# A change to a kernel

A Trainium2 kernel in raw Bass. Each change is traced through the code before it is run; then its result is given, and at the end why.

## The inputs

From the reference program:

~~~python
D_MODEL = 1024
BATCH = 1
SEQ = 256
DEPTH = 1
DEC_BATCH = 8
DEC_SEQ = 1
PAST_LEN = 256
PAGE_SIZE = 128
HEAD_DIM = 64
N_HEADS = D_MODEL // HEAD_DIM
ATTN_WIDTH = N_HEADS * HEAD_DIM
ROT_DIM = HEAD_DIM // 4
ROPE_THETA = 500000.0
MOBA_BLOCK = 256
MOBA_TOPK = 3
Q_CHUNK = 64
SSM_HEAD_DIM = 64
SSM_WIDTH = D_MODEL
SSM_HEADS = SSM_WIDTH // SSM_HEAD_DIM
SSM_GROUPS = 2
D_STATE = 128
CONV_W = 4
SSD_CHUNK = 128
CONV_DIM = SSM_WIDTH + 2 * SSM_GROUPS * D_STATE
MIX_WIDTH = ATTN_WIDTH + SSM_WIDTH
IN_COLS = 3 * ATTN_WIDTH + SSM_WIDTH + CONV_DIM + SSM_HEADS
PEER_HEADS = 8
PEER_NKEYS = 128
PEER_EXPERTS = PEER_NKEYS * PEER_NKEYS
PEER_QDIM = 256
PEER_TOPK = 16
PEER_CHUNK = 256
EPS = 1e-6
NEG_INF = -1e30
kernel_name = 'hybrid_moba_ssd_peer_step'
~~~

The reference program's inputs, by name, type and shape:

~~~text
x_prompt: float32 [1, 256, 1024]
x_sample: float32 [8, 1, 1024]
cache_k: float32 [1, 20, 128, 16, 64]
cache_v: float32 [1, 20, 128, 16, 64]
page_table: int32 [8, 2]
state_conv: float32 [1, 8, 3, 1536]
state_ssm: float32 [1, 8, 16, 64, 128]
g_mix: float32 [1, 1024]
w_in: float32 [1, 1024, 5648]
conv_w: float32 [1, 4, 1536]
conv_b: float32 [1, 1536]
dt_bias: float32 [1, 16]
a_log: float32 [1, 16]
d_skip: float32 [1, 16]
g_attn: float32 [1, 1024]
g_ssd: float32 [1, 1024]
w_out: float32 [1, 2048, 1024]
g_ffn: float32 [1, 1024]
peer_wq: float32 [1, 1024, 2048]
peer_keys: float32 [1, 8, 2, 128, 128]
peer_u: float32 [1, 16384, 1024]
peer_v: float32 [1, 16384, 1024]
g_final: float32 [1024]
~~~

## The kernel

This version passes the check below. Parts that the changes do not touch are left out, as marked.

~~~python
import math
from contextlib import ExitStack
import numpy as np
import concourse.bass as bass
from concourse import mybir
ALU = mybir.AluOpType
ACT = mybir.ActivationFunctionType
F32 = mybir.dt.float32
F32R = mybir.dt.float32r
BF16 = mybir.dt.bfloat16
U32 = mybir.dt.uint32
I32 = mybir.dt.int32
AX_X = mybir.AxisListType.X
P = 128
D = 1024
KD = D // P
TP = 256
NB = 8
NT = TP + NB
TT = TP // P
TILES = TT + 1
HD = 64
NH = 16
PAST = 256
PAGE = 128
NPG = PAST // PAGE
ROT = HD // 4
GROUPS = 2
CONV_W = 4
CONV_CH = 12
# ... lines 31 to 33 left out
PROJ = 4 * KD + CONV_CH
MIXC = 2 * KD
PH = 8
NKEY = 128
TOPK = 16
RING = 4
HS, NS = 4, 6
N_IN, N_OUT, N_Q = PROJ, KD * MIXC // KD, 2 * PH
EPS = 1e-6
SCALE = HD ** -0.5
NEG = -1e30
GRP = 4
NG = NKEY // GRP
PIECE = 4 * P
RAW = 8
# ... lines 49 to 55 stand in the diff
C_SWAP = C_LAST
C_HM = C_CM + P
C_SB = C_HM + NH
C_ALL = C_SB + NB
(P_GMIX, P_CW, P_CB, P_DSK, P_GAT, P_GSSD, P_GFFN, P_GFIN, P_DTB, P_ALOG) = np.cumsum(
    [0, KD, CONV_CH * CONV_W, CONV_CH, KD, KD, KD, KD, KD, 1]).tolist()
P_ALL = P_ALOG + 1
def constants():
# ... lines 64 to 66 left out
    half = ROT // 2
# ... lines 68 to 90 left out
def build(nc, t):
    ctx = ExitStack()
    with ctx:
        def sb(name, shape, dt=F32, where=ctx):
            return where.enter_context(nc.sbuf_tensor(name, shape, dt))
        def ps(name, where, shape=(P, 512)):
            return where.enter_context(nc.psum_tensor(name, list(shape), F32))
        stage_sems = []
        def sem(name):
            stage_sems.append(nc.alloc_semaphore(name=name))
            return stage_sems[-1]
# ... lines 102 to 108 left out
        par = sb("par", [P, P_ALL])
        ring = sb("ring", [P, RING, KD, P])
        res = sb("res", [P, KD, NT])
        rffn = sb("rffn", [P, NT])
        ig = sb("ig", [P, 3, NT])
        ident = cst[:, C_ID:C_ID + P]
        ones = cst[:, C_ONE:C_ONE + P]
# ... lines 116 to 120 left out
            def link(*ins):
                for x in ins:
                    x.then_inc(s, 1)
                n[0] += len(ins)
                eng.wait_ge(s, n[0])
# ... lines 126 to 128 left out
            def link(*ins):
                for x in ins:
                    x.then_inc(s, 1)
                n[0] += len(ins)
                eng.wait_ge(s, base + n[0])
            return link
        def opened(eng, *sems):
            for s in sems:
                eng.sem_inc(s, 1)
# ... lines 138 to 166 left out
        row = sb("row", [NH, 2, TP], where=st)
# ... lines 168 to 176 left out
        def part(flat, at, *shape):
            n = math.prod(shape)
            names = "abcde"[:len(shape)]
            flat = flat[:, at:at + n]
            if len(shape) == 1:
                return flat
            return flat.rearrange(f"p ({' '.join(names)}) -> p {' '.join(names)}", **dict(zip(names[1:], shape[1:])))
# ... lines 184 to 189 left out
        spot = 2 * GROUPS * NB * P
# ... lines 191 to 218 left out
        outs = [0]
        def store(eng, dst, src, n=1):
            outs[0] += n
            return eng.dma_start(dst, src).then_inc(out_done, 16)
# ... lines 223 to 235 left out
        rows, x_turned, bcd, x_copied, xw_ready, d_ready, eb_ready, e_ready, w_ready, hb_ready, h0_copied, h1_done, y_ready, y_done = map(
            sem, ("rows", "x_turned", "bcd", "x_copied", "xw_ready", "d_ready", "eb_ready", "e_ready", "w_ready", "hb_ready",
                  "h0_copied", "h1_done", "y_ready", "y_done"))
# ... lines 239 to 252 left out
        CT = [CONV_CH - 4 + n for n in range(4)] + list(range(KD))
        N_PAGES = 2 * NB * NPG
        with nc.Block() as block:
            @block.sync
            def _(sp):
# ... lines 258 to 272 left out
                def page(n):
# ... lines 274 to 276 left out
                    at = sp.value_load(ptab[0:1, b * NPG + g:b * NPG + g + 1], min_val=0, max_val=t["n_pool"] - 1)
# ... lines 278 to 592 left out
            def _(act):
# ... lines 594 to 603 left out
                def copy(i):
                    at = CT[i] if i < CONV_CH else (Q0, K0, V0, Z0)[(i - CONV_CH) % 4] + (i - CONV_CH) // 4
                    act.wait_ge(ring_used[i % RING], i // RING + 2)
                    nc.scalar.copy(proj[:, at, :], pj[i % 2][:, 0:NT]).then_inc(pj_copied, 1)
# ... lines 608 to 690 left out
                def sample_exps(b):
                    act.wait_ge(max6, b + 1)
                    nc.scalar.activation(p6[:, b], (swb, yb)[b % 2][0:NH, 0:PAST], ACT.Exp, bias=s6[:, 2, b:b + 1], scale=SCALE,
                                         accum_out=s6[:, 3, b:b + 1])
# ... lines 695 to 722 left out
            def _(dve):
# ... lines 724 to 729 left out
                def link(*ins):
                    for x in ins:
                        n = mark(x)
                    dve.wait_ge(own, n)
# ... lines 734 to 792 left out
                for k in range(TT):
                    last = acs[:, (k + 1) * P - 1:(k + 1) * P]
# ... lines 795 to 810 left out
                for k in range(TT):
                    at = k * GROUPS * P
# ... lines 813 to 819 left out
                def head_rows(c):
                    if c:
                        dve.wait_ge(bcd, c)
                    for j in range(2):
                        at = C_ID + 2 * c + j
                        ins = nc.vector.tensor_scalar(row[:, j], acs[:], cst[0:NH, at:at + 1], None, ALU.mult)
                    ins.then_inc(rows, 1)
                def ssd_in(c):
# ... lines 828 to 830 left out
                    for k in range(TT):
                        te = tokh[:, k, 2, 2 * c:2 * c + 2].unsqueeze(2).broadcast_to([P, 2, HD])
                        ins = nc.vector.tensor_tensor(xw[:, k].rearrange("p (j f) -> p j f", j=2),
# ... lines 834 to 836 left out
                    for j in range(2):
                        for k in range(TT):
                            ins = nc.vector.tensor_scalar(dec[:, j, k * P:(k + 1) * P], bcp[:, j * TP + k * P:j * TP + (k + 1) * P],
                                                          tokh[:, k, 0, 2 * c + j:2 * c + j + 1], 0.0, ALU.subtract, ALU.min)
                    ins.then_inc(d_ready, 1)
                def ssd_weights(c):
                    g = c * GROUPS // KD
                    for j in range(2):
# ... lines 845 to 850 left out
                        ins = nc.vector.tensor_tensor(cs[:, j], eb[:, j], proj[:, C0 + g, P:TP], ALU.mult)
                    ins.then_inc(w_ready, 1)
                def ssd_state(c):
                    dve.wait_ge(h0_copied, c + 1)
                    for j in range(2):
                        f = slice(j * HD, (j + 1) * HD)
                        ins = nc.vector.scalar_tensor_tensor(out=h1[:, c, f], in0=h0[:, f], scalar=eb[:, j, P - 1:P],
# ... lines 858 to 860 left out
                def ssd_out(c):
                    dve.wait_ge(y_ready, c + 1)
                    for j in range(2):
                        r = slice(j * HD, (j + 1) * HD)
                        ins = nc.vector.scalar_tensor_tensor(out=mix[r, c + KD, 0:TP], in0=proj[r, c + X0, 0:TP],
# ... lines 866 to 877 left out
                def rope(c, n):
                    at = (Q0, K0)[n] + c
# ... lines 880 to 882 left out
                    first = mark(nc.vector.tensor_tensor(tmp[:, 0], proj[:, at, :], rope_c, ALU.mult))
# ... lines 884 to 887 left out
                def masked(c):
                    at = []
# ... lines 890 to 1005 left out
                for d in range(KD):
                    i = N_IN + 6 + d if d < 6 else N_IN + 2 * d + 1
                    dve.wait_ge(ring_used[i % RING], i // RING + 2)
                    nc.vector.tensor_tensor(res[:, d, :], res[:, d, :], out_bank[d][:, 0:NT], ALU.add).then_inc(res_done, 1)
                dve.wait_ge(res_done, KD)
        st.close()
        recycle()
        N_U = NPIECE // 2
# ... lines 1014 to 1035 stand in the diff
                    return flat
                return flat.rearrange(f"p ({' '.join(names)}) -> p {' '.join(names)}", **dict(zip(names[1:], shape[1:])))
            xn = view(KD, NT)
# ... lines 1039 to 1049 left out
            ab = view(2, TT, PH + 1, TOPK).bitcast(U32)
            abf = view(2, TT, PH + 1, TOPK)
            rs = view(TT, PH + 1)
# ... lines 1053 to 1066 stand in the diff
                "scaled", "sq8_done", "sum8", "var8", "root8", "sumt", "srep_done", "roott"))
            (keys_in, cleared, xn_done, x_split, sm_moved, found_done, exp8, sub8, g_done, back, turned8,
# ... lines 1069 to 1082 stand in the diff
                @block.sync
                def _(sp):
                    sp.dma_start(keys, t["keys"]).then_inc(keys_in, 16)
                    with sp.Fori(base + 1, base + N_Q // RING) as i:
                        load_ring(sp, i)
                    for r in range(RAW):
                        sp.wait_ge(ring_used[r // 2], base + N_Q // RING + 1)
                        sp.dma_start(raw[:, r], t["uv"][r]).then_inc(raw_full[r], 16)
                    for b in range(2):
                        sp.wait_ge(sc_copied[b], 4 * N_Q // RING + 1)
                    for h in range(PH):
                        sp.dma_start(scs2[h * NB:(h + 1) * NB], scs[0:NB, 2 * h:2 * h + 2]).then_inc(sm_moved, 16)
                    def stream(first, end):
                        with sp.Fori(first, end) as i:
                            for r in range(RAW):
                                sp.wait_ge(lo_done, i * RAW + (r - RAW + 1))
                                sp.dma_start(raw[:, r], t["uv"][i * RAW + r]).then_inc(raw_full[r], 16)
                    stream(1, R0 // 4 - 1)
                    sp.wait_ge(g_done, 2)
# ... lines 1102 to 1119 stand in the diff
                    def square_sums():
                        pe.wait_ge(sq8_done, KD)
# ... lines 1122 to 1127 stand in the diff
                        for n in range(TT + 1):
                            of = rffn[0:1, n * P:(n + 1) * P] if n < TT else srep[0:1]
                            mm = nc.tensor.matmul(stb[0:of.shape[1], n:n + 1], of, ones[0:1, 0:1], start=True, stop=True)
                        mm.then_inc(sumt, 1)
                    for i in range(N_Q // RING):
                        for kind, s in order:
# ... lines 1134 to 1141 left out
                            else:
# ... lines 1143 to 1146 left out
                                for k in range(TILES):
                                    n = min(P, NT - k * P)
                                    mm = nc.tensor.matmul(scb[b][0:n, k * P:(k + 1) * P], qst[:, s, k * P:k * P + n],
                                                          keys[:, i * RING + s, :], start=True, stop=True)
                                mm.then_inc(sc_ready[b], 1)
                            if i == 0 and (kind, s) == ("q", 1):
# ... lines 1153 to 1160 stand in the diff
                            r = 2 * j + a
                            pe.wait_ge(hi_done, turn * RAW + (r + 1))
                            for n, (m, x) in enumerate(((0, 0), (0, 1), (1, 0))):
                                if m == 1:
                                    pe.wait_ge(lo_done, turn * RAW + (r + 1))
# ... lines 1166 to 1169 left out
                            mm.then_inc(used, 1)
                    def route(m):
                        if m >= 2:
                            pe.wait_ge(g_kept, m - 1)
                        pe.wait_ge(g_b, m + 1)
                        for j in range(TG):
# ... lines 1176 to 1196 stand in the diff
                        for j in range(4):
                            up(i, j)
                    pe.wait_ge(found_done, 4)
                    pe.wait_ge(g_done, 2)
                    pe.wait_ge(back, 16 * PH)
                    for n in range(3):
                        if n == 2:
                            pe.wait_ge(ig_done, 1)
# ... lines 1205 to 1208 left out
                                            ).then_inc(turned8, 1)
                    for s in range(LATE):
                        up((R0 + s) // 4, (R0 + s) % 4)
# ... lines 1212 to 1225 stand in the diff
                    def high(piece):
                        r = piece % RAW
                        act.wait_ge(raw_full[r], 16 * (piece // RAW) + 16)
                        if piece >= HL:
                            act.wait_ge(used, piece - HL + 1)
                        nc.scalar.copy(hl[:, r % HL, 0], raw[:, r]).then_inc(hi_done, 1)
                    for k in range(KD):
                        nc.scalar.activation(sq8[:, k], res[:, k], ACT.Square).then_inc(sq8_done, 1)
                    for i in range(N_Q // RING):
                        for kind, s in order:
                            b = s % 2
                            if kind == "q":
                                act.wait_ge(ring_used[s], i + (base + 2))
                                act.wait_ge(sc_ready[b], i * 2 + 1)
                                nc.scalar.copy(qst[:, s], qb[s][:, 0:NT]).then_inc(q_copied[s], 1)
# ... lines 1241 to 1246 stand in the diff
                                    nc.scalar.copy(rtok[0:PH * NB, TT:TT + 1], stb[0:PH * NB, TT:TT + 1]).then_inc(roott, 1)
                            else:
                                act.wait_ge(sc_ready[b], i * 2 + (s // 2 + 2))
                                nc.scalar.copy(scp[:, i * RING + s].rearrange("p t n -> p (t n)"), scb[b][:, 0:TP]
                                               ).then_inc(sc_copied[b], 1)
                                nc.scalar.copy(scs[0:NB, i * RING + s, :], scb[b][0:NB, TP:TP + P]).then_inc(sc_copied[b], 1)
# ... lines 1253 to 1255 left out
                    nc.scalar.copy(akey, iota).then_inc(key_laid, 1)
                    def gelu(row):
                        act.wait_ge(used, 2 * row + 2)
                        src, cut = ub[row % 2], TG * min(max(row - R0, 0), NTG)
                        if row == R0:
# ... lines 1261 to 1268 stand in the diff
                    def keep(m):
                        act.wait_ge(g_out, m + 1)
                        nc.scalar.copy(acts[:, R0 + m + 1:NKEY, m * TG:(m + 1) * TG].rearrange("p c t -> p t c"),
                                       rb[m % 2][:].rearrange("p (t c) -> p t c", t=TG)[:, :, R0 + m + 1:NKEY]).then_inc(g_kept, 1)
# ... lines 1273 to 1281 left out
                    def weighted_high(g, n):
                        if g == 0:
                            act.wait_ge(used, N_U)
                            act.wait_ge(g_out, NTG)
                            act.wait_ge(row_done, LATE - 1)
                        else:
                            act.wait_ge(used, g * RAW + (N_U - RAW))
                        nc.scalar.copy(split[:, g % 2, 2 * n], acts[:, g * GRP + n, :]).then_inc(wg_hi, 1)
                    for n in range(GRP):
                        weighted_high(0, n)
                    for g in range(NG):
                        for n in range(RAW):
                            piece = N_U + HL + g * RAW + n
                            if piece < NPIECE:
# ... lines 1296 to 1307 stand in the diff
                        nc.vector.tensor_scalar(xn[:, k], res[:, k], par[:, P_GFFN + k:P_GFFN + k + 1], None, ALU.mult
                                                ).then_inc(scaled, 1)
                    nc.vector.memset(siu[:, :, :, PH], 0).then_inc(cleared, 1)
# ... lines 1311 to 1313 left out
                    for n in range(BR):
                        w = BW // BR
                        nc.vector.tensor_scalar(bkey[:, n, 0:w], iota[:, 0:w], float(n * w), None, ALU.add).then_inc(cleared, 1)
                    dve.wait_ge(cleared, 4 + BR)
                    nc.vector.tensor_copy(tick[:, 1:2], tick[:, 0:1]).then_inc(x_split, 1)
# ... lines 1319 to 1321 left out
                    nc.vector.reciprocal(rffn[:], rffn[:]).then_inc(var8, 1)
                    def split_x():
                        dve.wait_ge(root8, 1)
                        nc.vector.tensor_copy(srep[0:1].rearrange("p (h b) -> p h b", h=PH), rffn[0:1, TP:NT].unsqueeze(1).broadcast_to([1, PH, NB])
                                              ).then_inc(srep_done, 1)
# ... lines 1327 to 1335 stand in the diff
                        link(*[nc.vector.max_index(idx[:, 0:8], val[:, 0:8], src) for src, spare, val, idx in lanes])
                        link(*[nc.vector.match_replace(spare, val[:, 0:8], src, -3e38) for src, spare, val, idx in lanes])
                        link(*[nc.vector.max(val[:, 8:16], spare) for src, spare, val, idx in lanes])
# ... lines 1339 to 1380 left out
                    nc.vector.reciprocal(rs, rs).then_inc(g_done, 1)
# ... lines 1382 to 1384 left out
                    for n in range(3):
                        dve.wait_ge(turned8, n + 1)
# ... lines 1387 to 1392 stand in the diff
                        ts = slice(m * TG, (m + 1) * TG)
                        nc.vector.tensor_tensor(av[:, m % 2], akey.unsqueeze(1).broadcast_to([P, TG, P]),
                                                ig[:, 1, ts].unsqueeze(2).broadcast_to([P, TG, P]), ALU.is_equal)
                        for j in range(TG):
                            at = m * TG + j
                            hot = nc.vector.tensor_scalar(bv[:, m % 2, j], bkey[:, :, 0:BW // BR], ig[:, 0, at:at + 1],
                                                          ig[:, 2, at:at + 1], ALU.is_equal, ALU.mult)
                        hot.then_inc(g_b, 1)
                    def weigh(m):
                        dve.wait_ge(g_mm, m + 1)
                        dve.wait_ge(gelu_done, R0 + m + 1)
# ... lines 1404 to 1406 left out
                    def finish(row):
                        cut = TG * min(row - R0, NTG)
                        dve.wait_ge(gelu_done, row + 1)
                        dve.wait_ge(g_kept, min(row - R0, NTG))
                        nc.vector.tensor_tensor(acts[:, row, 0:cut], acts[:, row, 0:cut], gtmp[:, row % 2, 0:cut],
                                                ALU.mult).then_inc(row_done, 1)
# ... lines 1413 to 1421 left out
                    def parts(g, p):
                        for s in range(GRP):
# ... lines 1424 to 1453 stand in the diff
    x = {k: np.asarray(v) for k, v in inputs.items()}
    n_pool = x["cache_k"].shape[1]
    col = lambda a: np.ascontiguousarray(a.reshape(-1, P).T)
# ... lines 1457 to 1465 left out
    par = np.zeros((P, P_ALL), np.float32)
    for at, v in ((P_GMIX, col(x["g_mix"][0])), (P_CB, col(x["conv_b"][0])), (P_DSK, col(np.repeat(x["d_skip"][0], HD))),
                  (P_GAT, col(x["g_attn"][0])), (P_GSSD, col(x["g_ssd"][0])), (P_GFFN, col(x["g_ffn"][0])),
                  (P_GFIN, col(x["g_final"])),
                  (P_CW, x["conv_w"][0].T.reshape(CONV_CH, P, CONV_W).transpose(1, 0, 2).reshape(P, -1))):
        par[:, at:at + v.shape[1]] = v
    par[0:NH, P_DTB], par[0:NH, P_ALOG] = x["dt_bias"][0], x["a_log"][0]
    ins = {
# ... lines 1474 to 1477 left out
        "keys": x["peer_keys"][0].reshape(2 * PH, NKEY, P).transpose(2, 0, 1),
        "state_conv": x["state_conv"][0].reshape(NB, CONV_W - 1, CONV_CH, P).transpose(3, 2, 0, 1),
        "state_ssm": x["state_ssm"][0].reshape(NB, KD, P, P).transpose(2, 1, 0, 3),
# ... lines 1481 to 1491 stand in the diff
    arrays = {}
    for name, a in ins.items():
        a = np.ascontiguousarray(a)
        arrays[f"in_{name}"] = a
# ... lines 1496 to 1504 stand in the diff
    conv_p = np.asarray(r["out_conv_p"]).transpose(2, 1, 0).reshape(1, 1, CONV_W - 1, -1)
    conv_s = np.asarray(r["out_conv_s"]).transpose(2, 3, 1, 0).reshape(1, NB, CONV_W - 1, -1)
# ... lines 1507 to 1511 left out
~~~

## The check

Each version is built for the chip and then run in the instruction-level simulator with its race detector on. The run must end, and the outputs must be finite and agree with the reference within bounds. A version can fail by a data race, a semaphore race, a deadlock, NaN or inf, wrong values, a read of memory that it has not written, or a refusal by the build. The simulator fills memory that was never written with NaN and refuses most reads of bytes that still belong to an earlier tile. The race detector takes semaphore waits and drains, with what follows from them, as order. Queue order serves between TensorE's matmuls and transposes, except in the row-tile case below; on another engine it does not order a compute instruction's write after an earlier compute instruction's read, whatever the distance. It also counts as data races, when nothing orders them, two engines on one PSUM bank and 32-partition quadrant, reads included; two matmuls from different row tiles of one tiling mode into one bank and quadrant; and two Pool instructions in which different Q7 cores both read or both write the same 16 partitions, the cores being counted from each operand's start partition. A wait on an engine's compute instruction covers its earlier compute instructions. Most reads of SBUF or PSUM bytes last written under another tensor's name are refused, padding included.

## Change 1, to the kernel above

~~~diff
--- before.py
+++ after.py
@@ -49,7 +49,11 @@
 HL = 4
 NPIECE = 2 * NKEY * D // PIECE
 TG = 4
-NTG = NT // TG
+NTG = TP // TG
+GS = 12
+GD = 16
+GX = 28
+LO_V = (3, 7)
 R0 = 60
 BR, BW = 5, 130
 C_ID, C_ONE, C_IOTA, C_LAST, C_ROPC, C_ROPS, C_AM, C_CM = np.cumsum([0, P, P, P, P, NT, NT, 3 * P]).tolist()
@@ -1014,22 +1018,32 @@
         MT = TT * P
         LATE = NKEY - R0
         with ExitStack() as s8:
-            split = sb("split", [P, 2, KD, NT], F32R, where=s8)
-            acts = sb("acts", [P, NKEY, NT], where=s8)
+            split = sb("split", [P, 2, KD, TP], F32R, where=s8)
+            acts = sb("acts", [P, NKEY, TP], where=s8)
             hl = sb("hl", [P, HL, 2, PIECE], F32R, where=s8)
             av = sb("av", [P, 2, TG, P], where=s8)
             bv = sb("bv", [P, 2, TG, BW], where=s8)
             bkey = sb("bkey", [P, BR, BW // BR + 2], where=s8)
-            gtmp = sb("gtmp", [P, 2, NT], where=s8)
+            gtmp = sb("gtmp", [P, 2, TP], where=s8)
             warm = sb("warm", [P, 1], where=s8)
-            sq10, y10 = acts[:, 0:KD], acts[:, KD:2 * KD]
+            xst = sb("xst", [NB, D], where=s8)
+            eidx = sb("eidx", [P, NB], I32, where=s8)
+            hdot = sb("hdot", [P, 2, NB], where=s8)
+            wz = sb("wz", [P, NB, NB], where=s8)
+            ss = sb("ss", [P, TILES, 2], where=s8)
+            rs10 = sb("rs10", [P, TILES], where=s8)
+            head = acts[:].rearrange("p r n -> p (r n)")
+            rows8 = part(head, 0, NB, D)
+            xb, prod = part(head, NB * D, 2, D), part(head, (NB + 2) * D, D)
+            gfin, y10 = part(head, (NB + 3) * D, D), part(head, (NB + 4) * D, TILES, D)
+            sqd = part(head, (NB + 4 + TILES) * D, D)
             tail = acts[:, R0:NKEY].rearrange("p r n -> p (r n)")
             spot = [0]
             def view(*shape):
                 n = math.prod(shape)
                 at = spot[0]
                 spot[0] += n
-                assert spot[0] <= LATE * NT
+                assert spot[0] <= LATE * TP
                 names = "abcde"[:len(shape)]
                 flat = tail[:, at:at + n]
                 if len(shape) == 1:
@@ -1053,14 +1067,14 @@
             tick = view(2)
             rtok = view(TT + 1)
             srep = view(PH * NB)
-            sq8, xs = acts[:, 0:KD], acts[:, KD:2 * KD]
+            sq8, xs = part(head, 0, KD, NT), part(head, KD * NT, KD, NT)
             found = view(3, TT, PH + 1, TOPK)
             fsm = keys[0:NB, 0:3].rearrange("p n (h k) -> p n h k", h=PH)
             raw = ring[:].rearrange("p (a s) k n -> p (a s k n)", a=1).rearrange("p (r n) -> p r n", r=RAW)
             bank = [ps(f"bank{i}", s8) for i in range(8)]
             qb, scb, tb = bank[4:8], bank[2:4], bank[4:6]
             s8b, stb = bank[0], bank[1]
-            ub, rb, vb = bank[0:2], bank[2:4], bank[4:8]
+            ub, rb, acc, smp = bank[0:2], bank[2:4], bank[4:8], bank[0:2]
             akey = bank[7][:, 0:P]
             sib = [part(bank[6], 0, 2, PH + 1, TOPK), part(bank[7], P, 2, PH + 1, TOPK)]
             scaled, sq8_done, sum8, var8, root8, sumt, srep_done, roott = map(sem, (
@@ -1069,14 +1083,17 @@
              ig_done, key_laid) = map(sem, (
                  "keys_in", "cleared", "xn_done", "x_split", "sm_moved", "found_done", "exp8", "sub8",
                  "g_done", "back", "turned8", "ig_done", "key_laid"))
-            squared10, sum10, var10, root10, y_done = map(sem, ("squared10", "sum10", "var10", "root10", "y10_done"))
+            (xst_ready, xst_done, eidx_done, u_in, x_in8, dot_done, gelu_s, wz_zero, wz_done, v_in, smp_done, gfin_in, acc_done, sq10, var10, root10,
+             y_done, lo_dve) = map(sem, (
+                 "xst_ready", "xst_done", "eidx_done", "u_in", "x_in8", "dot_done", "gelu_s", "wz_zero", "wz_done", "v_in", "smp_done",
+                 "gfin_in", "acc_done", "sq10", "var10", "root10", "y10_done", "lo_dve"))
             q_copied = [sem(f"q_copied{i}") for i in range(RING)]
             sc_ready = [sem(f"sc_ready{i}") for i in range(2)]
             sc_copied = [sem(f"sc_copied{i}") for i in range(2)]
             raw_full = [sem(f"raw_full{i}") for i in range(RAW)]
-            (hi_done, lo_done, used, gelu_done, g_b, g_mm, g_out, g_kept, row_done, wg_hi, wg_done, acc_done) = map(sem, (
-                "hi_done", "lo_done", "piece_used", "gelu_done", "g_b", "g_mm", "g_out", "g_kept", "row_done", "wg_hi", "wg_done",
-                "acc_done"))
+            (hi_done, lo_done, used, gelu_done, g_b, g_mm, g_out, g_kept, row_done, wg_hi, wg_done) = map(sem, (
+                "hi_done", "lo_done", "piece_used", "gelu_done", "g_b", "g_mm", "g_out", "g_kept", "row_done", "wg_hi", "wg_done"))
+            LO_P = [r for r in range(RAW) if r not in LO_V]
             base = (N_IN + N_OUT) // RING
             order = [("q", 0), ("q", 1), ("s", 0), ("q", 2), ("s", 1), ("q", 3), ("s", 2), ("s", 3)]
             with nc.Block() as block:
@@ -1102,18 +1119,69 @@
                     sp.wait_ge(found_done, 4)
                     for h in range(PH):
                         sp.dma_start(fsm[:, :, h], found[h * NB:(h + 1) * NB, :, 0, PH]).then_inc(back, 16)
-                    stream(R0 // 4 - 1, NPIECE // RAW)
-                    for n in range(4):
-                        sp.wait_ge(y_done, 2 * n + 2)
-                        store(sp, t["y_out"][:, 2 * n:2 * n + 2], y10[:, 2 * n:2 * n + 2])
+                    stream(R0 // 4 - 1, N_U // RAW)
+                    def v_piece(g, r):
+                        return t["v_rows"][bass.ds(g * GRP + r // 2, 1)].rearrange("a p n -> p (a n)")[:, r % 2 * (D // 2):(r % 2 + 1) * (D // 2)]
+                    for r in range(RAW):
+                        sp.wait_ge(lo_done, N_U - RAW + r + 1)
+                        sp.dma_start(raw[:, r], v_piece(0, r)).then_inc(raw_full[r], 16)
+                    def v_stream(first, end):
+                        with sp.Fori(first, end) as i:
+                            for r in range(RAW):
+                                if r in LO_V:
+                                    sp.wait_ge(lo_dve, i * len(LO_V) + (LO_V.index(r) + 1 - len(LO_V)))
+                                else:
+                                    sp.wait_ge(lo_done, i * len(LO_P) + (N_U + LO_P.index(r) + 1 - len(LO_P)))
+                                sp.dma_start(raw[:, r], v_piece(i, r)).then_inc(raw_full[r], 16)
+                    v_stream(1, GD - 1)
+                    for b in range(NB):
+                        if b == 0:
+                            sp.wait_ge(wg_done, GRP * GS)
+                            sp.wait_ge(wg_hi, GRP * GS)
+                            sp.dma_start(gfin, t["g_fin"]).then_inc(gfin_in, 16)
+                        if b >= 2:
+                            sp.wait_ge(dot_done, b - 1)
+                        sp.dma_start(xb[:, b % 2], xst[b:b + 1].broadcast_to([P, D])).then_inc(x_in8, 16)
+                        if b >= 1:
+                            v_stream(GD - 2 + b, GD - 1 + b)
+                    v_stream(GD - 2 + NB, NG)
+                    for n in range(2 * TT + 2):
+                        k, half = (TT, n) if n < 2 else ((n - 2) // 2, n % 2)
+                        rows = NB if k == TT else P
+                        sp.wait_ge(y_done, n + 1)
+                        store(sp, t["y_out"][k * P:k * P + rows, half * (D // 2):(half + 1) * (D // 2)],
+                              y10[0:rows, k, half * (D // 2):(half + 1) * (D // 2)])
                     sp.wait_ge(out_done, 16 * outs[0])
                 @block.gpsimd
                 def _(pool):
-                    with pool.Fori(0, NPIECE // RAW) as i:
+                    def low(piece, r):
+                        pool.wait_ge(hi_done, piece + 1)
+                        nc.gpsimd.tensor_tensor(hl[:, r % HL, 1], raw[:, r], hl[:, r % HL, 0].bitcast(F32),
+                                                ALU.subtract).then_inc(lo_done, 1)
+                    def v_lows(first, end):
+                        with pool.Fori(first, end) as i:
+                            for r in LO_P:
+                                low(i * RAW + (N_U + r), r)
+                    with pool.Fori(0, N_U // RAW) as i:
                         for r in range(RAW):
-                            pool.wait_ge(hi_done, i * RAW + (r + 1))
-                            nc.gpsimd.tensor_tensor(hl[:, r % HL, 1], raw[:, r], hl[:, r % HL, 0].bitcast(F32),
-                                                    ALU.subtract).then_inc(lo_done, 1)
+                            low(i * RAW + r, r)
+                    v_lows(0, GS)
+                    pool.wait_ge(wg_done, GRP * GS)
+                    pool.wait_ge(wg_hi, GRP * GS)
+                    pool.wait_ge(eidx_done, 1)
+                    for b in range(NB):
+                        nc.gpsimd.indirect_dma_start(rows8[:, b], None, t["u_rows"], bass.IndirectOffsetOnAxis(ap=eidx[:, b:b + 1], axis=0)
+                                                     ).then_inc(u_in, 16)
+                        if b % 4 == 3:
+                            v_lows(GS + b // 4, GS + b // 4 + 1)
+                    v_lows(GS + 2, GD + NB)
+                    for b in range(NB):
+                        pool.wait_ge(dot_done, b + 1)
+                        nc.gpsimd.indirect_dma_start(rows8[:, b], None, t["v_flat"], bass.IndirectOffsetOnAxis(ap=eidx[:, b:b + 1], axis=0)
+                                                     ).then_inc(v_in, 16)
+                        if b % 4 == 3:
+                            v_lows(GD + NB + b // 4, GD + NB + b // 4 + 1)
+                    v_lows(GD + NB + 2, NG)
                 @block.tensor
                 def _(pe):
                     opened(pe, *sc_ready)
@@ -1122,6 +1190,12 @@
                         for k in range(KD):
                             mm = nc.tensor.matmul(s8b[:, 0:NT], ones, sq8[:, k], start=(k == 0), stop=(k == KD - 1))
                         mm.then_inc(sum8, 1)
+                    def turn_samples():
+                        pe.wait_ge(xn_done, 1)
+                        pe.wait_ge(roott, 2)
+                        for k in range(KD):
+                            nc.tensor.transpose(smp[k // 4][0:NB, k % 4 * P:(k % 4 + 1) * P], xs[:, k, TP:NT], ident
+                                                ).then_inc(xst_ready, 1)
                     def scales_by_token():
                         pe.wait_ge(root8, 1)
                         pe.wait_ge(srep_done, 1)
@@ -1153,8 +1227,10 @@
                                 square_sums()
                             if i == 2 and (kind, s) == ("q", 1):
                                 scales_by_token()
+                            if i == 3 and (kind, s) == ("q", 1):
+                                turn_samples()
                     def up(turn, j, wait=True):
-                        out = ub[j % 2][:, 0:NT]
+                        out = ub[j % 2][:, 0:TP]
                         if wait:
                             pe.wait_ge(gelu_done, turn * 4 + (j - 1))
                         for a in range(2):
@@ -1176,21 +1252,44 @@
                             mm = nc.tensor.matmul(rb[m % 2][:, j * P:(j + 1) * P], av[:, m % 2, j], bv[:, m % 2, j, 0:P],
                                                   start=True, stop=True)
                         mm.then_inc(g_mm, 1)
-                    def down(g, p):
-                        pe.wait_ge(wg_done, g * GRP + GRP)
-                        for d in range(KD):
-                            pe.wait_ge(acc_done, g * KD + (d - 3 + 4))
-                            pe.wait_ge(hi_done, g * RAW + (d + 1 + N_U))
-                            out = vb[d % 4][:, 0:NT]
-                            for n, (m, x) in enumerate(((0, 0), (0, 1), (1, 0))):
-                                if m == 1:
-                                    pe.wait_ge(lo_done, g * RAW + (d + 1 + N_U))
-                                for s in range(GRP):
-                                    mm = nc.tensor.matmul(out, hl[:, d % HL, m, s * P:(s + 1) * P], split[:, p, 2 * s + x],
-                                                          start=(s == 0 and n == 0), stop=(s == GRP - 1 and n == 2))
-                            mm.then_inc(used, 1)
+                    def down(g, p, last=False):
+                        for s in range(GRP):
+                            pe.wait_ge(wg_done, g * GRP + (s + 1))
+                            for half in range(2):
+                                r = 2 * s + half
+                                end = last and s == GRP - 1
+                                pe.wait_ge(hi_done, g * RAW + (N_U + r + 1))
+                                for a, m in ((0, 0), (1, 0), (0, 1)):
+                                    if m == 1:
+                                        if r in LO_V:
+                                            pe.wait_ge(lo_dve, g * len(LO_V) + (LO_V.index(r) + 1))
+                                        else:
+                                            pe.wait_ge(lo_done, g * len(LO_P) + (N_U + LO_P.index(r) + 1))
+                                    for k in range(TT):
+                                        mm = nc.tensor.matmul(acc[2 * k + half][:], split[:, p, 2 * s + a, k * P:(k + 1) * P],
+                                                              hl[:, r % HL, m], start=False, stop=(end and m == 1))
+                                        if end and m == 1:
+                                            mm.then_inc(acc_done, 1)
+                                if end:
+                                    continue
+                                mm.then_inc(used, 1)
+                    def residual(out, rows, at):
+                        for k in range(KD):
+                            nc.tensor.matmul(out[k // 4][0:rows, k % 4 * P:(k % 4 + 1) * P], res[:, k, at:at + rows], ident,
+                                             start=(k % 4 == 0), stop=False)
+                    def samples():
+                        pe.wait_ge(gelu_done, NKEY)
+                        residual(smp, NB, TP)
+                        pe.wait_ge(wz_done, 1)
+                        for b in range(NB):
+                            pe.wait_ge(v_in, 16 * (b + 1))
+                            for half in range(2):
+                                mm = nc.tensor.matmul(smp[half][0:NB], wz[:, b], rows8[:, b, half * (D // 2):(half + 1) * (D // 2)],
+                                                      start=False, stop=(b == NB - 1))
+                        mm.then_inc(smp_done, 1)
                     pe.wait_ge(x_split, 3)
                     pe.wait_ge(roott, 2)
+                    pe.wait_ge(xst_done, 2)
                     for j in range(4):
                         up(0, j, wait=j > 1)
                     with pe.Fori(1, R0 // 4) as i:
@@ -1212,14 +1311,15 @@
                         if s < NTG:
                             route(s)
                     pe.wait_ge(row_done, LATE - 1)
-                    opened(pe, *[acc_done] * 4)
-                    with pe.Fori(0, NG // 2) as i:
+                    pe.wait_ge(ig_done, 3)
+                    for k in range(TT):
+                        residual(acc[2 * k:2 * k + 2], P, k * P)
+                    with pe.Fori(0, GX // 2) as i:
                         for p in range(2):
                             down(i * 2 + p, p)
-                    for k in range(KD):
-                        pe.wait_ge(squared10, k + 1)
-                        mm = nc.tensor.matmul(rb[0][:, 0:NT], ones, sq10[:, k], start=(k == 0), stop=(k == KD - 1))
-                    mm.then_inc(sum10, 1)
+                    samples()
+                    for g in range(GX, NG):
+                        down(g, g % 2, g == NG - 1)
                 @block.scalar
                 def _(act):
                     opened(act, *q_copied, *sc_copied)
@@ -1241,6 +1341,10 @@
                                 if i == 0 and s == 2:
                                     act.wait_ge(var8, 1)
                                     nc.scalar.activation(rffn[:], rffn[:], ACT.Sqrt).then_inc(root8, 1)
+                                if i == N_Q // RING - 1 and s == 2:
+                                    for half in range(2):
+                                        act.wait_ge(xst_ready, 4 * half + 4)
+                                        nc.scalar.copy(xst[:, half * (D // 2):(half + 1) * (D // 2)], smp[half][0:NB]).then_inc(xst_done, 1)
                                 if i == 2 and s == 2:
                                     act.wait_ge(sumt, 1)
                                     nc.scalar.copy(rtok[:, 0:TT], stb[:, 0:TT]).then_inc(roott, 1)
@@ -1261,8 +1365,8 @@
                             act.wait_ge(ig_done, 3)
                         if row > R0 + 2:
                             act.wait_ge(row_done, row - R0 - 2)
-                        if cut < NT:
-                            ins = nc.scalar.activation(acts[:, row, cut:NT], src[:, cut:NT], ACT.Gelu)
+                        if cut < TP:
+                            ins = nc.scalar.activation(acts[:, row, cut:TP], src[:, cut:TP], ACT.Gelu)
                         if cut:
                             ins = nc.scalar.activation(gtmp[:, row % 2, 0:cut], src[:, 0:cut], ACT.Gelu)
                         ins.then_inc(gelu_done, 1)
@@ -1296,12 +1400,25 @@
                                 high(piece)
                             if n < GRP and g < NG - 1:
                                 weighted_high(g + 1, n)
+                        if g == GD + NB:
+                            act.wait_ge(dot_done, NB)
+                            nc.scalar.activation(hdot[:, 1], hdot[:, 0], ACT.Gelu).then_inc(gelu_s, 1)
                     nc.scalar.activation(warm[:], ones[:, 0:1], ACT.Sqrt)
-                    for d in range(KD):
-                        act.wait_ge(acc_done, (NG - 1) * KD + 4 + d + 1)
-                        nc.scalar.activation(sq10[:, d], res[:, d], ACT.Square).then_inc(squared10, 1)
+                    act.wait_ge(smp_done, 1)
+                    for half in range(2):
+                        nc.scalar.activation(sqd[0:NB, half * (D // 2):(half + 1) * (D // 2)], smp[half][0:NB], ACT.Square,
+                                             accum_out=ss[0:NB, TT, half:half + 1]).then_inc(sq10, 1)
                     act.wait_ge(var10, 1)
-                    nc.scalar.activation(gtmp[:, 0], gtmp[:, 1], ACT.Sqrt).then_inc(root10, 1)
+                    nc.scalar.activation(rs10[0:NB, TT:TT + 1], rs10[0:NB, TT:TT + 1], ACT.Sqrt).then_inc(root10, 1)
+                    act.wait_ge(sq10, 2)
+                    for n, (k, half) in enumerate(((0, 0), (1, 0), (0, 1), (1, 1))):
+                        act.wait_ge(acc_done, n + 1)
+                        nc.scalar.activation(prod[:, 0:D // 2], acc[2 * k + half][:], ACT.Square, accum_out=ss[:, k, half:half + 1]
+                                             ).then_inc(sq10, 1)
+                        act.wait_ge(sq10, n + 3)
+                        if half:
+                            act.wait_ge(var10, k + 2)
+                            nc.scalar.activation(rs10[:, k:k + 1], rs10[:, k:k + 1], ACT.Sqrt).then_inc(root10, 1)
                 @block.vector
                 def _(dve):
                     for k in range(KD):
@@ -1327,9 +1444,9 @@
                         dve.wait_ge(scaled, KD)
                         nc.vector.tensor_tensor(xs, xn, rffn[:].unsqueeze(1).broadcast_to([P, KD, NT]), ALU.mult).then_inc(xn_done, 1)
                         dve.wait_ge(xn_done, 1)
-                        nc.vector.tensor_copy(split[:, 0], xs).then_inc(x_split, 1)
+                        nc.vector.tensor_copy(split[:, 0], xs[:, :, 0:TP]).then_inc(x_split, 1)
                         dve.wait_ge(x_split, 2)
-                        nc.vector.tensor_tensor(split[:, 1], xs, split[:, 0].bitcast(F32), ALU.subtract).then_inc(x_split, 1)
+                        nc.vector.tensor_tensor(split[:, 1], xs[:, :, 0:TP], split[:, 0].bitcast(F32), ALU.subtract).then_inc(x_split, 1)
                     split_x()
                     def top16(lanes):
                         link(*[nc.vector.max(val[:, 0:8], src) for src, spare, val, idx in lanes])
@@ -1387,6 +1504,9 @@
                         nc.vector.tensor_copy(ig[:, n], tb[n % 2][:, 0:NT]).then_inc(ig_done, 1)
                     dve.wait_ge(ig_done, 3)
                     dve.wait_ge(key_laid, 1)
+                    nc.vector.scalar_tensor_tensor(out=eidx[:], in0=ig[:, 0, TP:NT], scalar=float(P), in1=ig[:, 1, TP:NT],
+                                                   op0=ALU.mult, op1=ALU.add).then_inc(eidx_done, 1)
+                    nc.vector.memset(wz[:], 0.0).then_inc(wz_zero, 1)
                     def one_hots(m):
                         if m >= 2:
                             dve.wait_ge(g_mm, m - 1)
@@ -1424,30 +1544,54 @@
                             dve.wait_ge(wg_hi, g * GRP + (s + 1))
                             nc.vector.tensor_tensor(split[:, p, 2 * s + 1], acts[:, g * GRP + s, :], split[:, p, 2 * s].bitcast(F32),
                                                     ALU.subtract).then_inc(wg_done, 1)
-                    def add(g, ds):
-                        for d in ds:
-                            dve.wait_ge(used, g * RAW + (d + 1 + N_U))
-                            nc.vector.tensor_tensor(res[:, d], res[:, d], vb[d % 4][:, 0:NT], ALU.add).then_inc(acc_done, 1)
+                    def low(g, n):
+                        r = LO_V[n]
+                        dve.wait_ge(hi_done, g * RAW + (N_U + r + 1))
+                        nc.vector.tensor_tensor(hl[:, r % HL, 1], raw[:, r], hl[:, r % HL, 0].bitcast(F32), ALU.subtract).then_inc(lo_dve, 1)
+                    def dot(b):
+                        dve.wait_ge(u_in, 16 * (b + 1))
+                        dve.wait_ge(x_in8, 16 * (b + 1))
+                        link(nc.vector.tensor_tensor(prod, rows8[:, b], xb[:, b % 2], ALU.mult))
+                        nc.vector.tensor_reduce(hdot[:, 0, b:b + 1], prod, AX_X, ALU.add).then_inc(dot_done, 1)
+                        dve.wait_ge(dot_done, b + 1)
                     dve.wait_ge(row_done, LATE - 1)
                     dve.wait_ge(g_out, NTG)
                     parts(0, 0)
-                    with dve.Fori(0, NG // 2 - 1) as i:
+                    with dve.Fori(0, GD // 2) as i:
                         for p in range(2):
-                            add(i * 2 + p, range(2))
+                            low(i * 2 + p, 0)
                             parts(i * 2 + (p + 1), 1 - p)
-                            add(i * 2 + p, range(2, 8))
-                    add(NG - 2, range(2))
-                    parts(NG - 1, 1)
-                    add(NG - 2, range(2, 8))
-                    add(NG - 1, range(8))
-                    dve.wait_ge(sum10, 1)
-                    link(nc.vector.tensor_scalar(gtmp[:, 1], rb[0][:, 0:NT], 1.0 / D, EPS, ALU.mult, ALU.add))
-                    nc.vector.reciprocal(gtmp[:, 1], gtmp[:, 1]).then_inc(var10, 1)
-                    dve.wait_ge(root10, 1)
-                    dve.wait_ge(acc_done, NG * KD + 4)
-                    for k in range(KD):
-                        nc.vector.scalar_tensor_tensor(out=y10[:, k], in0=res[:, k], scalar=par[:, P_GFIN + k:P_GFIN + k + 1],
-                                                       in1=gtmp[:, 0], op0=ALU.mult, op1=ALU.mult).then_inc(y_done, 1)
+                            low(i * 2 + p, 1)
+                    for g in range(GD, NG):
+                        low(g, 0)
+                        if g < NG - 1:
+                            parts(g + 1, 1 - g % 2)
+                        if GD <= g < GD + NB:
+                            dot(g - GD)
+                        low(g, 1)
+                        if g == GD + NB + 1:
+                            dve.wait_ge(gelu_s, 1)
+                            dve.wait_ge(wz_zero, 1)
+                            nc.vector.tensor_tensor(wz[:].rearrange("p a b -> p (a b)")[:, ::NB + 1], hdot[:, 1], ig[:, 2, TP:NT], ALU.mult
+                                                    ).then_inc(wz_done, 1)
+                    def norm(k, rows, n):
+                        dve.wait_ge(sq10, n)
+                        link(nc.vector.tensor_tensor(rs10[0:rows, k:k + 1], ss[0:rows, k, 0:1], ss[0:rows, k, 1:2], ALU.add))
+                        link(nc.vector.tensor_scalar(rs10[0:rows, k:k + 1], rs10[0:rows, k:k + 1], 1.0 / D, EPS, ALU.mult, ALU.add))
+                        nc.vector.reciprocal(rs10[0:rows, k:k + 1], rs10[0:rows, k:k + 1]).then_inc(var10, 1)
+                    def scale(k, rows, n, out):
+                        dve.wait_ge(root10, n)
+                        for half in range(2):
+                            at = slice(half * (D // 2), (half + 1) * (D // 2))
+                            nc.vector.scalar_tensor_tensor(out=y10[0:rows, k, at], in0=out[half][0:rows], scalar=rs10[0:rows, k:k + 1],
+                                                           in1=gfin[0:rows, at], op0=ALU.mult, op1=ALU.mult).then_inc(y_done, 1)
+                    dve.wait_ge(gfin_in, 16)
+                    norm(TT, NB, 2)
+                    scale(TT, NB, 1, smp)
+                    norm(0, P, 5)
+                    scale(0, P, 2, acc[0:2])
+                    norm(1, P, 6)
+                    scale(1, P, 3, acc[2:4])
 def kernel(**inputs):
     import concourse.bacc as _bacc
     from concourse.bass_utils import run_bass_kernel_spmd as _run
@@ -1481,11 +1625,12 @@
         "page_table": x["page_table"].astype(np.int32).reshape(1, -1),
         "cache_k": x["cache_k"][0].reshape(n_pool, PAGE, KD, P).transpose(0, 3, 2, 1).reshape(n_pool, P, D),
         "cache_v": x["cache_v"][0].reshape(n_pool, PAGE, D),
-        "uv": np.concatenate([
-            x["peer_u"][0].reshape(NKEY, P, 2, KD // 2, P).transpose(0, 2, 4, 3, 1).reshape(-1, P, PIECE),
-            x["peer_v"][0].reshape(NG, GRP, P, KD, P).transpose(0, 3, 2, 1, 4).reshape(-1, P, PIECE)]),
+        "uv": x["peer_u"][0].reshape(NKEY, P, 2, KD // 2, P).transpose(0, 2, 4, 3, 1).reshape(-1, P, PIECE),
+        "u_rows": x["peer_u"][0].reshape(NKEY * P, D),
+        "v_rows": x["peer_v"][0].reshape(NKEY, P, D),
+        "g_fin": np.broadcast_to(x["g_final"], (P, D)),
     }
-    outs = {"y_out": (P, KD, NT), "k_out": (P, KD, NT), "v_out": (P, KD, NT), "conv_p": (P, CONV_CH, CONV_W - 1),
+    outs = {"y_out": (NT, D), "k_out": (P, KD, NT), "v_out": (P, KD, NT), "conv_p": (P, CONV_CH, CONV_W - 1),
             "conv_s": (P, CONV_CH, NB, CONV_W - 1), "ssm_p": (P, KD, P), "ssm_s": (P, KD, NB, P)}
     nc = _bacc.Bacc("TRN2", target_bir_lowering=False, num_devices=1)
     t = {"n_pool": n_pool}
@@ -1496,9 +1641,11 @@
         t[name] = nc.dram_tensor(f"in_{name}", a.shape, mybir.dt.from_np(a.dtype), kind="ExternalInput").ap()
     for name, shape in outs.items():
         t[name] = nc.dram_tensor(f"out_{name}", shape, F32, kind="ExternalOutput").ap()
+    t["v_flat"] = t["v_rows"].rearrange("c p n -> (c p) n")
     build(nc, t)
     r = _run(nc, [arrays], core_ids=[0]).results[0]
-    tok = {n: np.asarray(r[f"out_{n}"]).transpose(2, 1, 0).reshape(NT, D) for n in ("y_out", "k_out", "v_out")}
+    tok = {n: np.asarray(r[f"out_{n}"]).transpose(2, 1, 0).reshape(NT, D) for n in ("k_out", "v_out")}
+    tok["y_out"] = np.asarray(r["out_y_out"])
     heads = lambda a: (a[:TP].reshape(1, 1, TP, NH, HD), a[TP:].reshape(1, NB, 1, NH, HD))
     k_p, k_s = heads(tok["k_out"])
     v_p, v_s = heads(tok["v_out"])
~~~

### Trace

1. Hunks in order.
 - Constants: `NTG` = 64, `GS` = 12, `GD` = 16, `GX` = 28, `LO_V` = (3, 7).
 - Buffers: `split`, `acts`, `gtmp` narrow to `TP`; new `xst`, `eidx`, `hdot`, `wz`, `ss`, `rs10`; views `rows8`, `xb`, `prod`, `gfin`, `y10`, `sqd` on `head`; the `tail` bound becomes `LATE * TP`.
 - Views and banks: `sq8`, `xs` from `head`; `acc` = banks 4 to 7, `smp` = banks 0 and 1.
 - Semaphores: eighteen new names, `lo_dve` and `dot_done` among them; `LO_P` lists six slots.
 - SP: V pieces come from `v_rows`, interleaved with `xb` loads; new output stores.
 - Pool: `low`, `v_lows`, two series of indirect gathers.
 - PE: `turn_samples`, new `down`, `residual`, `samples`.
 - ACT: `xst` copies, Gelu of `hdot`, a final square and root sequence.
 - DVE: `eidx`, `wz`, `low`, `dot`, `norm`, `scale`.
 - Host: `uv` holds U only; `u_rows`, `v_rows`, `g_fin`, `v_flat`; `y_out` is `(NT, D)`.

2. Space. Per partition, `acts` loses 128*8*4 = 4096 B, `split` 2*8*8*4 = 512 B and `gtmp` 64 B, which is 4672 B. Added: 4096 + 32 + 64 + 256 + 24 + 12 = 4484 B. The sum shrinks. The `tail` bound drops to 68*256 = 17408 words; several `view` calls are left out, so that sum cannot be formed.

3. Does a `head` view land on rows still needed? `rows8` takes words 0 to 8191 (rows 0 to 31), `xb` rows 32 to 39, `prod` 40 to 43, `gfin` 44 to 47, `y10` 48 to 59, `sqd` 60 to 63. SP and Pool both wait for `wg_done` and `wg_hi` at `GRP * GS` = 48, so rows 0 to 47 have been read by ACT and DVE. `y10` and `sqd` are written after `smp_done`, which follows group 27 on PE and hence rows up to 111. Closed.

4. Are the sample transposes safe in banks 0 and 1? `turn_samples` waits for `roott` 2, so ACT has left `stb`, and for `xn_done` 1, so `xs` exists. ACT copies bank 0 only after `xst_ready` 4, when PE writes bank 1. PE waits `xst_done` 2 before `up` reuses the banks. Closed.

5. Does `start=False` in `down` accumulate correctly? `residual` starts at k = 0 and k = 4, one start per bank, and the other three column blocks find clear bits and overwrite; the Trainium skill, in "PSUM — Partial Sum Buffer", gives that rule for disjoint columns. Then `down` adds to set bits. The earlier users of banks 4 to 7 are closed by `ig_done` 3 and, for `akey`, by the chain `g_b`, `route`, `g_mm`, `g_out` and `row_done`.

6. Expert numbering: `av` compares `ig[:, 1]` along output partitions and `bv` compares `ig[:, 0]` along columns, which become `acts` rows. The expert is ig0*128 + ig1, as `eidx` computes. The diagonal `[:, ::NB + 1]` of 64 elements gives 0, 9, ..., 63, eight elements as in `hdot[:, 1]`. These agree.

7. Slot arithmetic for V pieces. `v_stream` at i = 1, r = 3 waits `lo_dve` >= 2 + (0 + 1 - 2) = 1, the subtraction for group 0. At i = 1, r = 0 it waits `lo_done` >= 6 + (256 + 0 + 1 - 6) = 257, the first V subtraction on Pool. Each reload follows the last read of its slot. `hl` slots follow `used`, which `down` raises after the m = 1 matmuls. No race here.

8. Which groups has SP loaded at each point? The printed loop over r loads group 0. `v_stream(1, GD - 1)` is `Fori(1, 15)`, groups 1 to 14; the end is exclusive, as the adjoining `stream(1, R0 // 4 - 1)` and `stream(R0 // 4 - 1, N_U // RAW)` show. Then the loop over b:
 - b = 0: waits at 48, loads `gfin` and `xb[:, 0]`, no stream.
 - b = 1: loads `xb[:, 1]`, then `v_stream(15, 16)`, group 15.
 - b = 2: `sp.wait_ge(dot_done, b - 1)` asks for 1, before `v_stream(16, 17)`, group 16.

9. Can `dot_done` reach 1 with only groups 0 to 15 loaded? The only increment is in `dot(b)`. On DVE the `Fori(0, GD // 2)` covers groups 0 to 15. The following loop at g = 16 runs, in queue order, `low(g, 0)`, `parts(17, 1)`, then `dot(0)`. `low(16, 0)` has r = 3 and executes `dve.wait_ge(hi_done, 16*8 + (256 + 3 + 1))`, that is 388.

10. Who can bring `hi_done` to 388? Only ACT's `high(piece)`, one increment per piece; the 388th is piece 387, slot 3. It waits `raw_full[3]` >= 16*(387 // 8) + 16 = 16*48 + 16 = 784. Loads of slot 3 so far: 32 for U and 16 for V groups 0 to 15, giving 48*16 = 768. The 49th load is r = 3 of `v_stream(16, 17)`. In fact piece 384 already stops ACT for lack of slot 0 of group 16.

11. Is there another way round? SP is one in-order stream and sits at `dot_done` 1 before issuing group 16. DVE sits at `low(16, 0)` before `dot(0)`. ACT sits at `raw_full[0]`. Pool's own V subtractions need `hi_done` too and never load `raw`; its U gathers satisfy `u_in` but `dot` is not reached. `opened` raises none of `dot_done`, `raw_full` or `hi_done` in a printed line. The cycle is SP waits on DVE, DVE waits on ACT, ACT waits on SP. Timing plays no part: the wait at b = 2 is one dot too strict for the group it holds back.

12. Remaining places. The end sequence has PE raise `acc_done` in the order acc[0], acc[2], acc[1], acc[3], and ACT squares (0,0), (1,0), (0,1), (1,1) in the same order; `prod` rewrites are separated by `sq10`. `used` stops at 510, while `high` needs at most 508. Neither place adds a fault, though execution does not get there.

13. Weighing: no earlier fault on the printed lines is certain, and the unseen `tail` sum is the only open build question. The wait cycle at group 16 is met on every schedule, so the forecast is a run that stops with SP, ACT and DVE waiting on each other.

Verdict before the run: it deadlocks (chance of passing: 4 in 100).

### Result

The version was refused by the build.

~~~text
ValueError: Cannot broadcast partition dimension for SBTensorHandle or PSumTensorHandle
  line 1645, in kernel: build(nc, t)
  line 1100, in build: @block.sync
  line 1144, in _: sp.dma_start(xb[:, b % 2], xst[b:b + 1].broadcast_to([P, D])).then_inc(x_in8, 16)
~~~

## Trying a fix

The message refuses `xst[b:b + 1].broadcast_to([P, D])`, the source added for `xb`: one SBUF partition may not be stretched over `P`. Its frames, lines 1645, 1100 and 1144, lead to that load. A repair can supply the row from memory whose leading dimension can be broadcast; a DRAM copy of `xst`, awaited before reading, does this without taking a PSUM bank. Steps 9 to 11 found a second fault: group 16 is streamed only after `dot_done` 1, which needs group 16. Streaming it first breaks that cycle. Counts 16*(b+1) on `x_in8`, `u_in` and `v_in` are also unsafe, since later unordered DMAs raise the same semaphore. Two slot semaphores and full counts of 16*NB cure these places.

~~~diff
--- before.py
+++ after.py
@@ -1094,4 +1094,5 @@
             (hi_done, lo_done, used, gelu_done, g_b, g_mm, g_out, g_kept, row_done, wg_hi, wg_done) = map(sem, (
                 "hi_done", "lo_done", "piece_used", "gelu_done", "g_b", "g_mm", "g_out", "g_kept", "row_done", "wg_hi", "wg_done"))
+            x_full = [sem(f"x_full{i}") for i in range(2)]
             LO_P = [r for r in range(RAW) if r not in LO_V]
             base = (N_IN + N_OUT) // RING
@@ -1140,9 +1141,12 @@
                             sp.wait_ge(wg_hi, GRP * GS)
                             sp.dma_start(gfin, t["g_fin"]).then_inc(gfin_in, 16)
+                            sp.wait_ge(xst_done, 2)
+                            sp.dma_start(t["x_rows"], xst[:]).then_inc(x_in8, 16)
+                            sp.wait_ge(x_in8, 16)
+                        if b >= 1:
+                            v_stream(GD - 2 + b, GD - 1 + b)
                         if b >= 2:
                             sp.wait_ge(dot_done, b - 1)
-                        sp.dma_start(xb[:, b % 2], xst[b:b + 1].broadcast_to([P, D])).then_inc(x_in8, 16)
-                        if b >= 1:
-                            v_stream(GD - 2 + b, GD - 1 + b)
+                        sp.dma_start(xb[:, b % 2], t["x_rows"][b:b + 1].broadcast_to([P, D])).then_inc(x_full[b % 2], 16)
                     v_stream(GD - 2 + NB, NG)
                     for n in range(2 * TT + 2):
@@ -1282,6 +1286,6 @@
                         residual(smp, NB, TP)
                         pe.wait_ge(wz_done, 1)
+                        pe.wait_ge(v_in, 16 * NB)
                         for b in range(NB):
-                            pe.wait_ge(v_in, 16 * (b + 1))
                             for half in range(2):
                                 mm = nc.tensor.matmul(smp[half][0:NB], wz[:, b], rows8[:, b, half * (D // 2):(half + 1) * (D // 2)],
@@ -1550,6 +1554,6 @@
                         nc.vector.tensor_tensor(hl[:, r % HL, 1], raw[:, r], hl[:, r % HL, 0].bitcast(F32), ALU.subtract).then_inc(lo_dve, 1)
                     def dot(b):
-                        dve.wait_ge(u_in, 16 * (b + 1))
-                        dve.wait_ge(x_in8, 16 * (b + 1))
+                        dve.wait_ge(u_in, 16 * NB)
+                        dve.wait_ge(x_full[b % 2], 16 * (b // 2 + 1))
                         link(nc.vector.tensor_tensor(prod, rows8[:, b], xb[:, b % 2], ALU.mult))
                         nc.vector.tensor_reduce(hdot[:, 0, b:b + 1], prod, AX_X, ALU.add).then_inc(dot_done, 1)
@@ -1631,5 +1635,5 @@
         "g_fin": np.broadcast_to(x["g_final"], (P, D)),
     }
-    outs = {"y_out": (NT, D), "k_out": (P, KD, NT), "v_out": (P, KD, NT), "conv_p": (P, CONV_CH, CONV_W - 1),
+    outs = {"y_out": (NT, D), "x_rows": (NB, D), "k_out": (P, KD, NT), "v_out": (P, KD, NT), "conv_p": (P, CONV_CH, CONV_W - 1),
             "conv_s": (P, CONV_CH, NB, CONV_W - 1), "ssm_p": (P, KD, P), "ssm_s": (P, KD, NB, P)}
     nc = _bacc.Bacc("TRN2", target_bir_lowering=False, num_devices=1)
~~~

The broadcast source is now in DRAM, and its write is awaited. Before SP waits for the dot of row b - 2, group 14 + b is loaded, so DVE can reach that dot. All U gathers precede Pool's subtractions for group 14, and all V gathers precede those for group 26, so the full counts are reachable. Two extra semaphores and 32768 B of DRAM are added. The unexecuted gathers, the left-out views and the final sequence remain the main risks. Chance of passing: 62 in 100.

The patched version passed the check.

The run confirms the whole patch for the check (it was not run on a chip): the build accepts the DRAM source, and the run ends with right values. The patch cures the fault and keeps the per-row dots. The reordered stream and the new semaphore counts were not tested one by one. Waiting for 16*NB on `u_in` and `v_in` gives up the overlap of the first dot and the first sample matmuls with later gathers.

## Why change 1 failed

The deciding rule comes from the builder's message: in an SBUF handle dim 0 is the partition dimension, and it may not grow from 1 to 128. The expression raises while the `sync` block is built at b = 0, before any semaphore value matters. Before the change there was no `xst`, and a printed broadcast such as that of `rffn[0:1, TP:NT]` leaves dim 0 at 1 and grows a later one.

On a chip. The build refuses this version, so no program exists and nothing reaches a chip.

The trace in hindsight. No step tested the source operand of the `xb` load. Step 1 lists "`xb` loads", step 8 says "loads `gfin` and `xb[:, 0]`", and both take the access pattern as legal. The declaration of `xst` beside `broadcast_to([P, D])` showed a partition broadcast. Step 13, "no earlier fault on the printed lines is certain", is therefore false, and so is its claim that the unseen `tail` sum is the only open build question.

The cycle of steps 8 to 11 recounts correctly, but was not run. The patched version lacks it: at b = 2 `v_stream(16, 17)` comes before the wait for `dot_done` 1.

The trace also missed that `u_in`, `v_in` and `x_in8` each count several DMAs in flight. A wait for a part of the total races with the increment of a later DMA that is ordered neither after the wait nor after the increments it counts. No run showed this; the patched version waits for the full count on the first two and gives the `xb` loads one semaphore for each value of `b % 2`.

Step 1 calls eighteen names new, but `acc_done`, `var10`, `root10` and `y_done` existed, so fourteen are new.

To carry over. When a change adds a `broadcast_to`, check which memory the source handle is in and whether dim 0 grows: this builder refuses that for SBUF and PSUM handles, and accepted it here for a DRAM tensor. Do this before tracing semaphores, since a build refusal comes before any wait cycle.
